# Reordering the seven-product FFN down-projection stage, its residual pieces and its PSUM layout

A Trainium2 kernel in Tile, reviewed for correctness before it was run.

## The reference

~~~python
import jax
import jax.numpy as jnp
from jax import lax
import numpy as np
D_MODEL = 1024
BATCH = 1
SEQ = 256
DEPTH = 1
HGRN_HEADS = 8
HGRN_DK = D_MODEL // HGRN_HEADS
HGRN_DV = D_MODEL // HGRN_HEADS
HGRN_CHUNK = 64
MOBA_HEADS = 8
MOBA_HD = D_MODEL // MOBA_HEADS
MOBA_BLOCK = 256
MOBA_TOPK = 3
MOBA_QCHUNK = 16
ROPE_THETA = 10000.0
D_FF = ((8 * D_MODEL + 3 * 256 - 1) // (3 * 256)) * 256
N_PROJ = 2 * HGRN_HEADS * HGRN_DK + 2 * HGRN_HEADS * HGRN_DV + 3 * MOBA_HEADS * MOBA_HD + 2 * D_MODEL
DN_ALPHA = (2.0 * DEPTH) ** 0.25
DN_BETA = (8.0 * DEPTH) ** -0.25
LN_EPS = 1e-5
RMS_EPS = 1e-6
kernel_name = 'hybrid_hgrn2_moba_deepnorm'
def layer_norm(x, w, b):
    xf = x.astype(jnp.float32)
    mu = jnp.mean(xf, axis=-1, keepdims=True)
    var = jnp.mean(jnp.square(xf - mu), axis=-1, keepdims=True)
    y = (xf - mu) * lax.rsqrt(var + LN_EPS) * w.astype(jnp.float32) + b.astype(jnp.float32)
    return y.astype(x.dtype)
def rms_norm(x, w):
    xf = x.astype(jnp.float32)
    y = xf * lax.rsqrt(jnp.mean(jnp.square(xf), axis=-1, keepdims=True) + RMS_EPS)
    return y * w.astype(jnp.float32)
def apply_rope(t):
    S, hd = t.shape[1], t.shape[-1]
    half = hd // 2
    inv_freq = ROPE_THETA ** (-jnp.arange(half, dtype=jnp.float32) / half)
    ang = jnp.arange(S, dtype=jnp.float32)[:, None] * inv_freq[None, :]
    cos = jnp.cos(ang)[None, :, None, :]
    sin = jnp.sin(ang)[None, :, None, :]
    tf = t.astype(jnp.float32)
    t1, t2 = tf[..., :half], tf[..., half:]
    return jnp.concatenate([t1 * cos - t2 * sin, t2 * cos + t1 * sin], axis=-1).astype(t.dtype)
def hgrn2_mixer(q, f_logit, inp, lb):
    B, S, H, dk = q.shape
    dv = inp.shape[-1]
    C = HGRN_CHUNK
    nc = S // C
    lb = lb.reshape(H, dk)
    z = f_logit.astype(jnp.float32)
    log_f = jnp.logaddexp(jnp.log(lb), jnp.log1p(-lb) + jax.nn.log_sigmoid(z))
    k = (1.0 - lb) * jax.nn.sigmoid(-z)
    qf = jax.nn.silu(q.astype(jnp.float32))
    v = inp.astype(jnp.float32)
    def to_chunks(t):
        return t.reshape(B, nc, C, H, t.shape[-1]).transpose(1, 0, 3, 2, 4)
    causal = jnp.tril(jnp.ones((C, C), dtype=bool))[:, :, None]
    def step(state, xs):
        qc, kc, vc, lfc = xs
        G = jnp.cumsum(lfc, axis=2)
        diff = G[:, :, :, None, :] - G[:, :, None, :, :]
        decay = jnp.exp(jnp.where(causal, diff, -jnp.inf))
        scores = jnp.einsum('bhtsd,bhtd,bhsd->bhts', decay, qc, kc)
        o = jnp.einsum('bhts,bhsv->bhtv', scores, vc) + jnp.einsum('bhtd,bhdv->bhtv', qc * jnp.exp(G), state)
        g_last = G[:, :, -1, :]
        new_state = jnp.exp(g_last)[..., None] * state + jnp.einsum(
            'bhsd,bhsv->bhdv', kc * jnp.exp(g_last[:, :, None, :] - G), vc)
        return new_state, o
    s0 = jnp.zeros((B, H, dk, dv), jnp.float32)
    _, o = lax.scan(step, s0, (to_chunks(qf), to_chunks(k), to_chunks(v), to_chunks(log_f)))
    return o.transpose(1, 0, 3, 2, 4).reshape(B, S, H, dv)
def moba_attention(q, k, v):
    B, S, H, hd = q.shape
    BLK = MOBA_BLOCK
    QC = MOBA_QCHUNK
    nb = -(-S // BLK)
    Sp = nb * BLK
    nq = S // QC
    topk = min(MOBA_TOPK, nb)
    scale = hd ** -0.5
    qh = q.transpose(0, 2, 1, 3)
    pad = ((0, 0), (0, 0), (0, Sp - S), (0, 0))
    kb = jnp.pad(k.transpose(0, 2, 1, 3), pad).reshape(B, H, nb, BLK, hd)
    vb = jnp.pad(v.transpose(0, 2, 1, 3), pad).reshape(B, H, nb, BLK, hd)
    k_mean = jnp.mean(kb.astype(jnp.float32), axis=3)
    gate = jnp.einsum('bhsd,bhnd->bhsn', qh.astype(jnp.float32), k_mean)
    own = jnp.arange(S) // BLK
    past = jnp.arange(nb)[None, :] < own[:, None]
    gate = jnp.where(past, gate, -jnp.inf)
    _, sel = lax.top_k(gate, topk)
    q_ch = qh.reshape(B, H, nq, QC, hd).transpose(2, 0, 1, 3, 4)
    sel_ch = sel.reshape(B, H, nq, QC, topk).transpose(2, 0, 1, 3, 4)
    gather = jax.vmap(jax.vmap(lambda blocks, ix: blocks[ix]))
    def attend(args):
        ci, qc, sc = args
        start = ci * QC
        qpos = start + jnp.arange(QC)
        ob = start // BLK
        kpos = ob * BLK + jnp.arange(BLK)
        k_own = lax.dynamic_index_in_dim(kb, ob, axis=2, keepdims=False)
        v_own = lax.dynamic_index_in_dim(vb, ob, axis=2, keepdims=False)
        k_sel = gather(kb, sc)
        v_sel = gather(vb, sc)
        s_sel = jnp.einsum('bhqd,bhqnkd->bhqnk', qc, k_sel).astype(jnp.float32) * scale
        valid = sc < (qpos // BLK)[:, None]
        s_sel = jnp.where(valid[..., None], s_sel, -jnp.inf).reshape(B, H, QC, topk * BLK)
        s_own = jnp.einsum('bhqd,bhkd->bhqk', qc, k_own).astype(jnp.float32) * scale
        s_own = jnp.where(kpos[None, :] <= qpos[:, None], s_own, -jnp.inf)
        p = jax.nn.softmax(jnp.concatenate([s_sel, s_own], axis=-1), axis=-1).astype(qc.dtype)
        p_sel = p[..., :topk * BLK].reshape(B, H, QC, topk, BLK)
        p_own = p[..., topk * BLK:]
        return (jnp.einsum('bhqnk,bhqnkd->bhqd', p_sel, v_sel)
                + jnp.einsum('bhqk,bhkd->bhqd', p_own, v_own))
    o = lax.map(attend, (jnp.arange(nq), q_ch, sel_ch))
    return o.transpose(1, 0, 3, 2, 4).reshape(B, S, H, hd)
def hybrid_layer(x, w_in, lb, hgrn_norm_w, w_branch_a, w_branch_b, b_gate, w_out,
                 ln1_w, ln1_b, w_ffn_in, w_ffn_down, ln2_w, ln2_b):
    B, S, D = x.shape
    proj = jnp.einsum('bsd,dn->bsn', x, w_in)
    sizes = (HGRN_HEADS * HGRN_DK, HGRN_HEADS * HGRN_DK, HGRN_HEADS * HGRN_DV, HGRN_HEADS * HGRN_DV,
             MOBA_HEADS * MOBA_HD, MOBA_HEADS * MOBA_HD, MOBA_HEADS * MOBA_HD, 2 * D_MODEL)
    offsets = np.cumsum(sizes)[:-1].tolist()
    hq, hf, hi, hg, mq, mk, mv, gate_logits = jnp.split(proj, offsets, axis=-1)
    o_a = hgrn2_mixer(hq.reshape(B, S, HGRN_HEADS, HGRN_DK), hf.reshape(B, S, HGRN_HEADS, HGRN_DK),
                      hi.reshape(B, S, HGRN_HEADS, HGRN_DV), lb)
    y_a = rms_norm(o_a, hgrn_norm_w.reshape(HGRN_HEADS, HGRN_DV)) * jax.nn.silu(
        hg.reshape(B, S, HGRN_HEADS, HGRN_DV).astype(jnp.float32))
    y_a = y_a.reshape(B, S, HGRN_HEADS * HGRN_DV).astype(x.dtype)
    q_b = apply_rope(mq.reshape(B, S, MOBA_HEADS, MOBA_HD))
    k_b = apply_rope(mk.reshape(B, S, MOBA_HEADS, MOBA_HD))
    y_b = moba_attention(q_b, k_b, mv.reshape(B, S, MOBA_HEADS, MOBA_HD)).reshape(B, S, MOBA_HEADS * MOBA_HD)
    z_a = jnp.einsum('bsc,cd->bsd', y_a, w_branch_a)
    z_b = jnp.einsum('bsc,cd->bsd', y_b, w_branch_b)
    g_a, g_b = jnp.split(jax.nn.sigmoid(gate_logits + b_gate), 2, axis=-1)
    mixed = jnp.einsum('bsc,cd->bsd', g_a * z_a + g_b * z_b, w_out)
    x = layer_norm(DN_ALPHA * x + mixed, ln1_w, ln1_b)
    h = jnp.einsum('bsd,df->bsf', x, w_ffn_in)
    h_gate, h_up = jnp.split(h, 2, axis=-1)
    y = jnp.einsum('bsf,fd->bsd', jax.nn.silu(h_gate) * h_up, w_ffn_down)
    return layer_norm(DN_ALPHA * x + y, ln2_w, ln2_b)
def setup_inputs(seed: int = 0) -> dict:
    key = jax.random.key(seed)
    ks = jax.random.split(key, 16)
    def nrm(k, shape, scale):
        return jax.random.normal(k, shape, jnp.float32) * scale
    d_a = HGRN_HEADS * HGRN_DV
    d_b = MOBA_HEADS * MOBA_HD
    return {
        'x': nrm(ks[0], (BATCH, SEQ, D_MODEL), 1.0),
        'w_in': nrm(ks[1], (DEPTH, D_MODEL, N_PROJ), D_MODEL ** -0.5),
        'lb_logits': nrm(ks[2], (DEPTH + 1, HGRN_HEADS * HGRN_DK), 0.1),
        'hgrn_norm_w': 1.0 + nrm(ks[3], (DEPTH, d_a), 0.02),
        'w_branch_a': nrm(ks[4], (DEPTH, d_a, D_MODEL), d_a ** -0.5),
        'w_branch_b': nrm(ks[5], (DEPTH, d_b, D_MODEL), d_b ** -0.5),
        'b_gate': nrm(ks[6], (DEPTH, 2 * D_MODEL), 0.1),
        'w_out': nrm(ks[7], (DEPTH, D_MODEL, D_MODEL), D_MODEL ** -0.5 * DN_BETA),
        'ln1_w': 1.0 + nrm(ks[8], (DEPTH, D_MODEL), 0.02),
        'ln1_b': nrm(ks[9], (DEPTH, D_MODEL), 0.02),
        'w_ffn_in': nrm(ks[10], (DEPTH, D_MODEL, 2 * D_FF), D_MODEL ** -0.5),
        'w_ffn_down': nrm(ks[11], (DEPTH, D_FF, D_MODEL), D_FF ** -0.5 * DN_BETA),
        'ln2_w': 1.0 + nrm(ks[12], (DEPTH, D_MODEL), 0.02),
        'ln2_b': nrm(ks[13], (DEPTH, D_MODEL), 0.02),
    }
def reference(x, w_in, lb_logits, hgrn_norm_w, w_branch_a, w_branch_b, b_gate, w_out,
              ln1_w, ln1_b, w_ffn_in, w_ffn_down, ln2_w, ln2_b):
    lower_bounds = jnp.cumsum(jax.nn.softmax(lb_logits.astype(jnp.float32), axis=0), axis=0)
    h = x
    for l in range(DEPTH):
        h = hybrid_layer(h, w_in[l], lower_bounds[l], hgrn_norm_w[l], w_branch_a[l], w_branch_b[l],
                         b_gate[l], w_out[l], ln1_w[l], ln1_b[l], w_ffn_in[l], w_ffn_down[l],
                         ln2_w[l], ln2_b[l])
    return h
_drawn_inputs = setup_inputs
def setup_inputs(seed=0):
    import zlib
    import numpy as np
    out = dict(_drawn_inputs(seed))
    spreads = {}
    factors = {'lb_logits': 8.0,
     'hgrn_norm_w': 24.97,
     'b_gate': 7.994,
     'ln1_w': 2.88,
     'ln1_b': 2.726,
     'ln2_w': 24.012,
     'ln2_b': 22.881,
     'w_branch_b': 3.19}
    for name, (base, spread) in spreads.items():
        noise = np.random.default_rng([zlib.crc32(name.encode()), seed]).standard_normal(out[name].shape)
        drawn = base * np.exp(spread * noise) if base else spread * noise
        out[name] = jnp.asarray(drawn.astype(out[name].dtype))
    for name, factor in factors.items():
        out[name] = (out[name] * factor).astype(out[name].dtype)
    return out
~~~

## The kernel before

This version passed the check below.

Parts that the change does not touch are left out, as marked.

~~~python
import math
from contextlib import ExitStack
import numpy as np
import concourse.bass as bass
import concourse.tile as tile
from concourse import mybir
from concourse._compat import with_exitstack
F32 = mybir.dt.float32
F32R = mybir.dt.float32r
U32 = mybir.dt.uint32
AF = mybir.ActivationFunctionType
ALU = mybir.AluOpType
PSUM = bass.MemoryType.PSUM
P = 128
T = 256
NT = T // P
D = 1024
KC = D // P
H = 8
FF = 2816
NF = FF // P
LEVELS = 7
ALPHA = 2.0 ** 0.25
LN_EPS = 1e-5
RMS_EPS = 1e-6
SCALE = P ** -0.5
NEG = -1e30
LOOKAHEAD = 3
GATES = (0, 1, 2, 3, )
PROJECTIONS = (0, 1, 2, 3, )
FIRST = ((768, 512), (768, 512), (1280,))
WARM = 10
EARLY = 4
HOLD_IN = 2
KQ = 8
KW = 16
PRODUCTS = (11, "u1", "u2", "u3", 22, "u4", 21)
GATE_PRODUCTS = (11, "u1", "u3", "u2", 21, 22, "u4")
GATES_BEHIND = (0, 2, 4, 5)
DOWN_ORDER = (0, 1, 3, 4, "a", 2, 6, 5)
DOWN_MIXES = (KQ, KW, NF - 2)
DOWN_GROUPS = ((0, 4), (8, 4), (16, 2))
SUMS_WITH = (2, 3, 4, 5, 6, 7, 8, 10, 9, 11, 12, 13, 14, 15, 23, 26,
             30, 32, 34, 36, 38, 39, 40, 41, 42, 43, 44, 45, 53, 54, 55, 57, 58, 59, 60, 61, 62, 64, 66, 68)
SUMS = (("u3", 12), ("u1", 11), ("u2", 11), ("u3", 22, "add"), ("u1", 12, "add"), ("u4", 21),
        ("u2", "u3", "add"), ("u4", "u2", "add"))
C_COS = 0
C_SIN = C_COS + T
C_CAUSAL = C_SIN + T
C_MASK = C_CAUSAL + 3 * P
C_END = C_MASK + LEVELS * P
ORDER = np.concatenate([np.arange(P), np.arange(T - 1, P - 1, -1)])
def shape_constants():
    c = np.zeros((P, C_END), np.float32)
    i = np.arange(P)
    c[:, C_CAUSAL:C_CAUSAL + P] = np.where(i[None, :] <= i[:, None], 0.0, NEG)
    c[:, C_CAUSAL + 2 * P:C_MASK] = np.where(i[None, :] >= i[:, None], 0.0, NEG)
    half = P // 2
    inv = np.float32(10000.0) ** (-np.arange(half, dtype=np.float32) / np.float32(half))
    ang = np.arange(T, dtype=np.float32)[:, None] * inv.astype(np.float32)[None, :]
    cos = np.cos(ang.astype(np.float64)).astype(np.float32)[ORDER].T
    sin = np.sin(ang.astype(np.float64)).astype(np.float32)[ORDER].T
    c[:, C_COS:C_COS + T] = np.concatenate([cos, cos], 0)
    c[:, C_SIN:C_SIN + T] = np.concatenate([-sin, sin], 0)
    for l in range(LEVELS):
        n = 2 ** l
        b, r = i >> (l + 1), (i >> l) & 1
        m = (b[:, None, None, None] == np.arange(64 // n)[None, None, :, None]) & \
            (r[:, None, None, None] == np.arange(2)[None, :, None, None]) & np.ones((1, 1, 1, n), bool)
        c[:, C_MASK + l * P:C_MASK + (l + 1) * P] = m.reshape(P, P)
    return np.concatenate([np.eye(P, dtype=np.float32), c], 1)
def plan():
    blocks, steps = [], []
    def block(*key):
        if key not in blocks:
            blocks.append(key)
        return blocks.index(key)
    def add(w, k0, kn, c0, n, held=False):
        steps.append((block(w, k0, kn, c0 if isinstance(c0, tuple) else (c0,), n), kn, held))
    def quarter(w, k0, c0, b, kn=KQ // 2):
        if isinstance(b, str):
            return w, k0, c0, b, kn
        i, j = divmod(b, 10)
        return block(w, k0 + (i - 1) * kn, kn, (c0 + (j - 1) * 512,), 512)
    def summed(*groups, ops=SUMS):
        return [(quarter(*g[:3], op[0], *g[3:]), quarter(*g[:3], op[1], *g[3:]), len(op) == 3)
                for op in ops for g in groups]
    def feat(w, c0, n):
        for c in range(c0, c0 + n, 256):
            add(w, 0, 8, c, 256)
    def tok(w, c0, n):
        for c in range(c0, c0 + n, 512):
            add(w, 0, 4, c, 512)
            add(w, 4, 4, c, 512)
    feat("w_in", 0, 1024)
    tok("w_in", 2048, 1024)
    feat("w_in", 8192, 1024)
    for n, b in enumerate(GATE_PRODUCTS):
        steps.append((quarter("w_in", 0, 3072, b), KQ // 2, False))
        if n in GATES_BEHIND:
            feat("w_in", 7168 + 256 * GATES_BEHIND.index(n), 256)
    for n, b in enumerate(GATE_PRODUCTS):
        steps.append((quarter("w_in", 0, 6144, b), KQ // 2, False))
        if n in GATES_BEHIND:
            i, c = divmod(GATES_BEHIND.index(n), 2)
# ... lines 106 to 111 left out
    for k in range(0, KC, 2):
        add("w_out", k, 2, 0, 1024)
    for j in range(0, EARLY, 2):
        for k in range(0, KC, 4):
            add("w_ffn_in", k, 4, (j * P, FF + j * P), 256, j < HOLD_IN)
    for j in range(EARLY, NF, 2):
        add("w_ffn_in", 0, 8, j * P, 256)
        add("w_ffn_in", 0, 8, FF + j * P, 256)
    for n in DOWN_ORDER:
        if n == "a":
            add("w_ffn_down", NF - 2, 2, 0, 1024)
            continue
        for k, kn in DOWN_GROUPS:
            steps.append((quarter("w_ffn_down", k, 0, PRODUCTS[n], kn), kn, False))
    sums = summed(("w_in", 0, 3072)) + summed(("w_in", 0, 6144), ops=SUMS[:5] + SUMS[6:7] + SUMS[5:6] + SUMS[7:]) + summed(*(("w_ffn_down", k, 0, kn) for k, kn in DOWN_GROUPS))
    return blocks, steps, sums
@with_exitstack
def hybrid_layer_kernel(ctx: ExitStack, tc, x, xw, vecs, wts, ln1_w, ln1_b, ln2_w, ln2_b, consts, out):
    nc = tc.nc
    pool = lambda name, bufs, **kw: ctx.enter_context(tc.tile_pool(name=name, bufs=bufs, **kw))
# ... lines 132 to 138 left out
    klp = scan.enter_context(tc.tile_pool(name="klp", bufs=1))
    hd2 = scan.enter_context(tc.tile_pool(name="hd2", bufs=2))
    mm = pool("mm", 4, space=PSUM)
    aux = pool("aux", 4, space=PSUM)
    def slot(name, dt=F32):
        return big.tile([P, 2048], dt, tag="s8", name=name)
    def r32(ap):
        return ap.bitcast(F32)
    class Pair:
        def __init__(self, name):
            self.parts = [slot(f"{name}{i}", F32R).rearrange("p (k u t) -> p k u t", k=KC // 2, u=2)
                          for i in range(2)]
        def __getitem__(self, key):
            u, ks, ts = key
            if isinstance(ks, int):
                i, ks = divmod(ks, KC // 2)
            else:
                i, k0 = divmod(ks.start, KC // 2)
                ks = slice(k0, k0 + ks.stop - ks.start)
            return self.parts[i][:, ks, u, ts]
        def both(self, k):
            i, k = divmod(k, KC // 2)
            return self.parts[i][:, k, :, :]
    class Part:
        def __init__(self, pair, u):
# ... lines 164 to 176 left out
    def split(dst_h, dst_l, src):
        nc.scalar.copy(dst_h, src)
        nc.vector.tensor_sub(dst_l, src, r32(dst_h))
    def ks_of(pieces):
        at = np.cumsum((0,) + tuple(pieces))
        return [slice(int(a), int(b)) for a, b in zip(at[:-1], at[1:])]
    def stage(pieces=None, eng=nc.vector):
# ... lines 184 to 188 left out
        src = source(at).rearrange("p (k c) -> p k c", k=k)
        view = lambda z: z[:, 0:src.shape[1] * src.shape[2]].rearrange("p (k c) -> p k c", k=k)
        home, tag = (late, "late") if state.get("four") and i % 4 == 0 else (wraw, "raw")
        raw = view(home.tile([P, 2048], F32, tag=tag, name=f"raw{i}"))
        if held:
            h, l = view(slot(f"wh{i}", F32R)), view(slot(f"wl{i}", F32R))
        else:
            h = view(whi.tile([P, 2048], F32R, tag="h", name=f"wh{i}"))
            l = view(wlo.tile([P, 2048], F32R, tag="l", name=f"wl{i}"))
        for ks in ks_of(pieces or (k,)):
            load = nc.sync.dma_start(raw[:, ks, :], src[:, ks, :])
            if i < EARLY:
                tc.keep_in_program_order(load)
            nc.scalar.copy(h[:, ks, :], raw[:, ks, :])
            yield
            eng.tensor_sub(l[:, ks, :], raw[:, ks, :], r32(h[:, ks, :]))
            yield
        ready.append((h, l))
        for _ in range(SUMS_WITH.count(i)):
            sum_weights(r32(l[:, 0, 0:1]))
    mark = cp.tile([P, 1], F32, tag="mark", name="mark")
    ticks = cp.tile([P, len(sums)], F32, tag="ticks", name="ticks")
    def sum_weights(behind):
        n = len(SUMS_WITH) - len(sums)
        dst, src, add = sums.pop(0)
        tick = ticks[:, n:n + 1]
        nc.vector.tensor_copy(tick, behind)
        tc.keep_in_program_order(nc.gpsimd.tensor_tensor(mark, tick, tick, op=ALU.add))
        more = dict(accum_op=ALU.add, max_dma_last_dim=2048) if add else {}
        tc.keep_in_program_order(nc.gpsimd.dma_start(source(dst), source(src), **more))
    def fetch(ahead=LOOKAHEAD):
        while state["next"] < len(loads) and len(ready) < 1 + ahead:
            list(stage())
        return ready.pop(0)
    def prefetch(n):
        for _ in range(n):
            list(stage())
    xTr = slot("xTr").rearrange("p (k t) -> p k t", k=KC)
    xP = Pair("xP")
    xTh, xTl = Part(xP, 0), Part(xP, 1)
    vec = cp.tile([P, 5 * H], F32, tag="vec", name="vec")
    ident = cp.tile([P, P], F32, tag="ident", name="ident")
    cst = klp.tile([P, C_END], F32, tag="cst", name="cst")
# ... lines 232 to 235 left out
    ones = klp.tile([P, P], F32R, tag="ones", name="ones")
    half = cp.tile([P, 4], F32, tag="half", name="half")
    nw = vec[:, 16:24]
    bg = vec[:, 24:40]
    lb = cp.tile([P, 2 * H], F32, tag="lb", name="lb")
    def lower_bounds():
        lbm = cp.tile([P, 4 * H], F32, tag="lbm", name="lbm")
# ... lines 243 to 245 left out
        lbe = cp.tile([P, 4 * H], F32, tag="lbe", name="lbe")
# ... lines 247 to 249 left out
        nc.vector.tensor_mul(lb[:, 0:H], lbe[:, 0:H], lbe[:, 3 * H:4 * H])
        nc.vector.tensor_scalar(lb[:, H:2 * H], lb[:, 0:H], -1.0, 1.0, op0=ALU.mult, op1=ALU.add)
    def feat_pair(name, ah=None, al=None, p=mm):
        ah, al = (xTh, xTl) if ah is None else (ah, al)
        wh, wl = fetch()
        ps = p.tile([P, 2, T], F32, tag="mm" if p is mm else "aux", name=name)
# ... lines 256 to 258 left out
    def wide_pair(name, p, tag, a, ahead=LOOKAHEAD):
        wh, wl = fetch(ahead)
        pss = []
        for f in range(2):
            ps = p.tile([P, 2, T], F32, tag=tag, name=f"{name}{f}")
            wcol = slice(f * P, (f + 1) * P)
            for k in range(KC):
                nc.tensor.matmul(ps, wh[:, k, wcol], a.both(k), start=(k == 0), stop=False)
                last = nc.tensor.matmul(ps[:, 0, :], wl[:, k, wcol], a[0, k, slice(0, T)],
                                        start=False, stop=(k == KC - 1))
            if state.get("kept") == 1 and f == 1:
                tc.keep_in_program_order(last)
            pss.append(ps)
        return pss
    def wide_sum(pss, dst):
        for f, z in enumerate(pss):
            nc.scalar.copy(dst[f], z[:, 1, :])
            nc.vector.tensor_add(dst[f], z[:, 0, :], dst[f])
    def block_product(ps, lh, ll, wh, wl, first=True, last=True):
        for k in range(KQ // 2):
            go = dict(skip_group_check=not (first and last))
            lead = nc.tensor.matmul(ps, lh[:, k, :], wh[:, k, :], start=first and k == 0, stop=False, **go)
            if k == 0 and state.get("kept") == 2:
                tc.keep_in_program_order(lead)
            nc.tensor.matmul(ps, lh[:, k, :], wl[:, k, :], start=False, stop=False, **go)
# ... lines 284 to 301 left out
    def first_k(k, pieces):
        raw = slot(f"first{k}")
        if k % 2 == 0:
            first[:] = [p.tile([P, 2048], F32R, tag=t, name=f"w{t}f{k}") for p, t in ((whi, "h"), (wlo, "l"))]
        h, l = [z[:, k % 2 * D:(k % 2 + 1) * D] for z in first]
        at = 0
        for n, c in enumerate(pieces):
            tc.keep_in_program_order(nc.sync.dma_start(raw[:, at:at + c], xw[:, k, at:at + c]))
            if n == 0:
# ... lines 311 to 316 left out
    first = []
    def feat_first(pss, k, wh, wl):
        for f0 in range(0, H, 4):
            for f in range(f0, f0 + 4):
                wcol = slice(f * P, (f + 1) * P)
                nc.tensor.matmul(pss[f], wh[:, wcol], xTh[:, k, :], start=(k == 0), stop=False)
                nc.tensor.matmul(pss[f], wh[:, wcol], xTl[:, k, :], start=False, stop=False)
                if k > 2:
                    nc.tensor.matmul(pss[f], wl[:, wcol], xTh[:, k, :], start=False, stop=(k == KC - 1))
            for f in range(f0, f0 + 4 if k < 3 else f0):
                wcol = slice(f * P, (f + 1) * P)
                nc.tensor.matmul(pss[f], wl[:, wcol], xTh[:, k, :], start=False, stop=False)
    def tok_chunk(name, evac):
        pss = [mm.tile([P, 512], F32, tag="mm", name=f"{name}_{t}") for t in range(NT)]
        for q in range(2):
            wh, wl = fetch()
            for t in range(NT):
                ts = slice(t * P, (t + 1) * P)
                for k in range(4):
                    kk = 4 * q + k
                    nc.tensor.matmul(pss[t], xTh[:, kk, ts], wh[:, k, :], start=(kk == 0), stop=False)
                    nc.tensor.matmul(pss[t], xTl[:, kk, ts], wh[:, k, :], start=False, stop=False)
                    nc.tensor.matmul(pss[t], xTh[:, kk, ts], wl[:, k, :], start=False, stop=(kk == KC - 1))
            yield
        for t in range(NT):
            evac(t, pss[t])
    halves = lambda z: z.rearrange("p (u h t) -> p u h t", u=NT, h=H)
    Fg, Kt, Qg = halves(slot("Fg")), halves(slot("Kt")), halves(slot("Qg"))
    by_half = lambda ps: ps.rearrange("p (u t) -> p u t", u=NT)
# ... lines 346 to 350 left out
    ET = mybir.EngineType
    with tc.manual_schedule(engines={ET.PE, ET.DVE, ET.Activation}):
        act = cp.tile([P, 2], F32, tag="act", name="act")
# ... lines 354 to 356 left out
        warm = aux.tile([P, P], F32, tag="aux", name="warm")
# ... lines 358 to 361 left out
        hf = [p.tile([P, T], F32, tag=t, name=f"hf{f}") for f, (p, t) in enumerate([(mm, "mm")] * 4 + [(aux, "aux")] * 4)]
# ... lines 363 to 370 left out
    for j in range(4):
# ... lines 372 to 375 left out
        sg = hd2.tile([P, 2, T], F32, tag="sg", bufs=3, name=f"sgq{j}")
# ... lines 377 to 400 left out
    def hgrn_steps():
# ... lines 402 to 407 left out
        for g in range(4):
            ps = aux.tile([P, 4, P], F32, tag="aux", name=f"sd{g}")
# ... lines 410 to 418 left out
        for l in range(LEVELS):
            n = 2 ** l
            nb = 64 // n
            KL = klp.tile([P, H, P], F32, tag="kl", name=f"kl{l}")
# ... lines 423 to 429 left out
            for g in range(2):
                ps = aux.tile([P, 4, P], F32, tag="aux", name=f"sc{l}_{g}")
# ... lines 432 to 453 left out
        SL = klp.tile([P, H, P], F32, tag="kl", name="SL")
        for g in range(2):
            ps = aux.tile([P, 4, P], F32, tag="aux", name=f"sc7_{g}")
# ... lines 457 to 463 left out
        for g in range(2):
            for u in range(NT):
                ps = aux.tile([P, 4, P], F32, tag="aux", name=f"o{g}{u}")
# ... lines 467 to 472 left out
                sq = hd2.tile([P, 4, P], F32, tag="sg", bufs=3, name=f"sq{g}{u}")
                st = sm.tile([P, 12], F32, tag="ost", name=f"ost{g}{u}")
# ... lines 475 to 483 left out
            for j in range(2):
                h0 = 4 * g + 2 * j
                pt = aux.tile([P, 2, T], F32, tag="aux", name=f"ot{g}{j}")
# ... lines 487 to 522 left out
    def quad_stage(name, ah, al, sh, sl, dst, final):
        plain = lambda t, k: (ah[:, k:k + KQ // 2, t * P:(t + 1) * P], al[:, k:k + KQ // 2, t * P:(t + 1) * P])
        mixed = lambda i: (sh[:, i], sl[:, i])
        b = [mm.tile([P, 512], F32, tag="mm", name=f"{name}{i}") for i in range(4)]
        p = hd2.tile([P, 512], F32, tag="sg", bufs=3, name=f"{name}p")
# ... lines 528 to 549 left out
        final(dst[:, 1, lo])
    def plain_copy(z, src=None):
        if src is not None:
            nc.scalar.copy(z, src)
    def gate_pair(g, name, b0, j, p=mm):
        cs = range(2 * j, 2 * j + 2)
        if g is gb or j in GATES:
# ... lines 557 to 573 left out
    state["kept"] = 2
    list(hg)
    state["kept"] = 0
    for t in range(NT):
        for ns in (lo, hi):
            nc.scalar.activation(hgs[:, t, ns], hgs[:, t, ns], AF.Silu)
    qT = slot("qT").rearrange("p (h t) -> p h t", h=H)
    kT = slot("kT").rearrange("p (h t) -> p h t", h=H)
    mv = slot("mv").rearrange("p (t d) -> p t d", t=NT)
    yb = Pair("yb")
    ybh, ybl = Part(yb, 0), Part(yb, 1)
    def rope_pair(nm, dst, j, p=mm):
        ps = feat_pair(f"m{nm}{j}", p=p)
        hs = slice(2 * j, 2 * j + 2)
        bc = lambda z: z[:, None, :].to_broadcast([P, 2, T])
        tmp = hd2.tile([P, 2, T], F32, tag="sg", bufs=3, name=f"rt{nm}{j}")
        scale = SCALE if nm == "q" else 1.0
        nc.scalar.mul(tmp[0:64], ps[64:P], scale)
        nc.scalar.mul(tmp[64:P], ps[0:64], scale)
        if nm == "q":
            nc.vector.scalar_tensor_tensor(dst[:, hs, :], ps, scale, bc(cos), op0=ALU.mult, op1=ALU.mult)
        else:
            nc.vector.tensor_mul(dst[:, hs, :], ps, bc(cos))
        nc.vector.tensor_mul(tmp, tmp, bc(sin))
        nc.vector.tensor_add(dst[:, hs, :], dst[:, hs, :], tmp)
    spares = []
    def spared(i):
        if not spares:
            spares.append(klp.tile([P, 2, 3 * P], F32, tag="kl", name="ms"))
        return spares[0][:, i, :]
    def moba_head(h):
        ps = mm.tile([P, 3 * P], F32, tag="mm", name=f"s{h}")
        nc.tensor.matmul(ps[:, 0:P], qT[:, h, 0:P], kT[:, h, 0:P], start=True, stop=True)
        nc.tensor.matmul(ps[:, P:3 * P], qT[:, h, P:T], kT[:, h, :], start=True, stop=True)
        s = hd2.tile([P, 3 * P], F32, tag="ms", name=f"ms{h}") if h % 4 < 2 else spared(h % 4 - 2)
        st = sm.tile([P, 8], F32, tag="st", bufs=4, name=f"st{h}")
        nc.vector.tensor_tensor(s, ps, causal, op=ALU.add)
        nc.vector.tensor_reduce(st[:, 2:3], s[:, 0:P], axis=mybir.AxisListType.X, op=ALU.max, negate=True)
        nc.vector.tensor_reduce(st[:, 3:4], s[:, P:3 * P], axis=mybir.AxisListType.X, op=ALU.max, negate=True)
        p = s
        nc.scalar.activation(p[:, 0:P], s[:, 0:P], AF.Exp, bias=st[:, 2:3], accum_out=st[:, 4:5])
# ... lines 615 to 619 left out
        pt = aux.tile([P, 3 * P], F32, tag="aux", name=f"pt{h}")
        for b in range(3):
            nc.tensor.transpose(pt[:, b * P:(b + 1) * P], p[:, b * P:(b + 1) * P], ident)
        pT = hd2.tile([P, P], F32, tag="pT", name=f"pT{h}")
        both = hd2.tile([P, 2, T], F32R, tag="sg", bufs=3, name=f"pTp{h}")
        pTh, pTl = both[:, 0, :], both[:, 1, :]
        split(pTh, pTl, pt[:, 0:T])
        nc.scalar.copy(pT, pt[:, T:3 * P])
        hd = slice(h * P, (h + 1) * P)
        po = aux.tile([P, T], F32, tag="aux", name=f"po{h}")
        nc.tensor.matmul(po, mvh[:, hd], pTh, start=True, stop=False)
        nc.tensor.matmul(po, mvl[:, hd], pTh, start=False, stop=False)
        nc.tensor.matmul(po, mvh[:, hd], pTl, start=False, stop=False)
        nc.tensor.matmul(po[:, P:T], mv[:, 1, hd], pT, start=False, stop=True)
        split(ybh[:, h, slice(0, T)], ybl[:, h, slice(0, T)], po)
        yield
# ... lines 636 to 644 left out
    for i, (nm, dst, j) in enumerate((("k", kT, 0), ("k", kT, 1), ("q", qT, 0), ("q", qT, 1))):
        next(values)
        rope_pair(nm, dst, j, aux)
        side.step((1, 1, 1, 1)[i])
    list(values)
    side.drain()
    mvp = slot("mvp", F32R).rearrange("p (i d) -> p i d", i=2)
    mvh, mvl = mvp[:, 0, :], mvp[:, 1, :]
    split(mvh, mvl, mv[:, 0, :])
    side.gens.append(moba_heads())
    for (nm, dst, j), n in ((("k", kT, 2), 1), (("q", qT, 2), 1), (("k", kT, 3), 1), (("q", qT, 3), 1)):
        rope_pair(nm, dst, j)
        side.step(n)
    for j in range(4):
        side.step()
        cs = slice(2 * j, 2 * j + 2)
        if j in PROJECTIONS:
            z = hd2.tile([P, 2, T], F32, tag="sg", bufs=3, name=f"za{j}s")
            wide_sum(wide_pair(f"za{j}", mm, "mm", yP[0]), [z[:, f, :] for f in range(2)])
        else:
            z = feat_pair(f"za{j}", yah[0], yal[0])
        nc.vector.tensor_mul(ga[:, cs, :], z, ga[:, cs, :])
# ... lines 667 to 672 left out
    kept = gate.tile([P, 2, 512], F32, tag="kept", name="kept")
    def zb_pair(j, ordered):
        z = kept[:, j % 2, :].rearrange("p (f t) -> p f t", f=2)
        more = stage() if ordered else iter(())
        wide_sum(wide_pair(f"zb{j}", mm, "mm", yb, 0 if ordered else LOOKAHEAD), [z[:, f, :] for f in range(2)])
        next(more, None)
        cs = slice(2 * j, 2 * j + 2)
        nc.vector.tensor_mul(gb[:, cs, :], z, gb[:, cs, :])
        nc.vector.tensor_add(ga[:, cs, :], ga[:, cs, :], gb[:, cs, :])
        next(more, None)
        split(mTh[:, cs, :], mTl[:, cs, :], ga[:, cs, :])
        list(more)
    for j in range(1):
        zb_pair(j, False)
    def bcast(name, w, b):
# ... lines 688 to 690 left out
        return t
    def rows_pass(parts, lhs, t, tiles, ktot, onto=False):
        ts = slice(t * P, (t + 1) * P)
        lh, ll = lhs
        for ps, n0 in parts:
            ns = slice(n0, n0 + ps.shape[1])
            for k0, wh, wl in tiles:
                for k in range(2):
                    kk = k0 + k
# ... lines 700 to 703 left out
    def layer_norm(name, t, parts, res, wb, r, store=None, made=()):
        stats = sm.tile([P, len(parts), 6], F32, tag="bst", name=f"{name}s{t}")
        for i, (ps, n0) in enumerate(parts):
            ns = slice(n0, n0 + ps.shape[1])
            if n0 // 512 in made:
                nc.vector.tensor_add(r[:, ns], r[:, ns], ps)
            else:
                nc.vector.scalar_tensor_tensor(r[:, ns], res[:, ns], ALPHA, ps, op0=ALU.mult, op1=ALU.add)
            nc.vector.bn_stats(stats[:, i, :], r[:, ns])
        ag = sm.tile([P, 4], F32, tag="bag", name=f"{name}a{t}")
        nc.vector.bn_aggr(ag[:, 0:2], stats)
        nc.vector.tensor_scalar(ag[:, 2:3], ag[:, 1:2], LN_EPS, None, op0=ALU.add)
        nc.gpsimd.tensor_tensor(ag[:, 3:4], ag[:, 2:3], half[:, 0:1], op=ALU.pow)
        halves = [slice(0, 512), slice(512, D)]
        for ns in halves:
            nc.vector.scalar_tensor_tensor(r[:, ns], r[:, ns], ag[:, 0:1], wb[:, 0, ns],
                                           op0=ALU.subtract, op1=ALU.mult)
        for ns in halves:
            nc.vector.scalar_tensor_tensor(r[:, ns], r[:, ns], ag[:, 3:4], wb[:, 1, ns],
                                           op0=ALU.mult, op1=ALU.add)
            if store is not None:
                nc.sync.dma_start(store[:, ns], r[:, ns])
    def row_parts(name, widths, n0=0):
        parts = []
        for i, (p, w) in enumerate(widths):
            parts.append((p.tile([P, w], F32, tag="aux" if p is aux else "mm", name=f"{name}{i}"), n0))
            n0 += w
        return parts
    xr = slot("xr").rearrange("p (t d) -> p t d", t=NT)
    nc.gpsimd.dma_start(xr, x.rearrange("(t p) d -> p t d", p=P))
    wb1 = bcast("wb1", ln1_w, ln1_b)
    x1 = slot("x1").rearrange("p (t d) -> p t d", t=NT)
    x1p = Pair("x1p")
    ah, al = [], []
    def more_a():
        i = len(ah)
        ah.append(slot(f"ah{i}", F32R).rearrange("p (k t) -> p k t", k=KC))
        al.append(slot(f"al{i}", F32R).rearrange("p (k t) -> p k t", k=KC))
    more_a()
    araw = [slot("araw0").rearrange("p (k t) -> p k t", k=KC)]
    def norm1(t):
        layer_norm("n1", t, pss[t], xr[:, t, :], wb1, x1[:, t, :])
    def norm1_transpose(t):
        ts = slice(t * P, (t + 1) * P)
        for g in range(2):
            ps = mm.tile([P, 4, P], F32, tag="mm", name=f"x1t{t}{g}")
            for a in range(4):
                k = 4 * g + a
                nc.tensor.transpose(ps[:, a, :], x1[:, t, k * P:(k + 1) * P], ident)
            ks = slice(4 * g, 4 * g + 4)
            split(x1p[0, ks, ts], x1p[1, ks, ts], ps)
    class FfnEarly:
        def __init__(self, t, j, first, second):
            self.t, self.j, self.w = t, j, (first, second)
            self.ts = slice(t * P, (t + 1) * P)
            self.ps = mm.tile([P, 2, 256], F32, tag="mm", name=f"fe{j}{t}")
# ... lines 760 to 766 left out
        def silu(self):
            self.sg = gate.tile([P, 256], F32, tag=f"sg{self.j % 4}", name=f"se{self.j}{self.t}")
            nc.scalar.activation(self.sg, self.ps[:, 0, :], AF.Silu)
            nc.vector.tensor_mul(self.sg, self.sg, self.ps[:, 1, :])
        def transpose(self):
            pt = aux.tile([P, 2, P], F32, tag="aux", name=f"fet{self.j}{self.t}")
            for a in range(2):
                nc.tensor.transpose(pt[:, a, :], self.sg[:, a * P:(a + 1) * P], ident)
            js = slice(self.j, self.j + 2)
            nc.scalar.copy(araw[0][:, js, self.ts], pt)
            if self.t == 0:
                split(ah[0][:, js, self.ts], al[0][:, js, self.ts], pt)
    lhs = (lambda kk: mTh[:, kk, :], lambda kk: mTl[:, kk, :])
    pss = [row_parts(f"wo{t}", [(aux, 512)] * 2) for t in range(NT)]
    with tc.manual_schedule(engines={ET.PE, ET.DVE, ET.Activation}):
        for j in range(1, 4):
            zb_pair(j, True)
        tiles = [(2 * q,) + fetch(0) for q in range(4)]
        for q in range(4):
            rows_pass(pss[0], lhs, 0, tiles[q:q + 1], KC)
        prefetch(1)
        norm1(0)
        prefetch(1)
        for q in range(4):
            if q == 3:
                norm1_transpose(0)
            rows_pass(pss[1], lhs, 1, tiles[q:q + 1], KC)
            if q in (0, 3):
                prefetch(1)
        early = [ready.pop(0) for _ in range(4)]
        e = [[FfnEarly(t, 2 * i, *early[2 * i:2 * i + 2]) for i in range(2)] for t in range(NT)]
        e[0][0].product(0)
        e[0][0].product(1)
# ... lines 800 to 818 left out
    def mixed_a(n):
        if n == 0:
            spare.extend(unit(slot(f"s{x}", F32R)) for x in "hl")
            spare.append(unit(gate.tile([P, 2048], F32R, tag="sb", name="sb")))
        kn = DOWN_GROUPS[n][1]
        if n == 2:
            third.extend(gate.tile([P, 2 * P], F32R, tag=f"sg{2 * i}", name=f"third{i}") for i in range(2))
        src = araw[n] if n < 2 else room.rearrange("p i f t -> p (i f) t")
        a = lambda t, i: src[:, i * kn:(i + 1) * kn, t * P:(t + 1) * P]
        s = kept.rearrange("p i c -> p (i c)")[:, 0:2 * kn * P].rearrange("p (i k t) -> p i k t", i=2, k=kn)
# ... lines 829 to 831 left out
            split(difference(n, m, 0), difference(n, m, 1), s[:, m])
        yield
        nc.vector.tensor_sub(s[:, 0], a(0, 0), s[:, 0])
        nc.vector.tensor_sub(s[:, 1], a(0, 1), s[:, 0])
        for m in range(2):
            split(difference(n, m + 2, 0), difference(n, m + 2, 1), s[:, m])
        yield
    third = []
    def difference(n, m, part):
        if m == 0:
            return (ah, al)[part][n][:, 0:DOWN_GROUPS[n][1], P:T]
        if n == 0:
            return spare[part][:, m]
        if n == 1:
            return spare[part][:, 0] if m == 1 else spare[2][:, 2 * part + m - 2]
        if m == 3:
            return third[part].rearrange("p (k t) -> p k t", k=2)
        return (ah, al)[part][n][:, 5 + m, :].rearrange("p (k t) -> p k t", k=2)
    state["four"] = True
    room = slot("room").rearrange("p (i f t) -> p i f t", i=4, f=2)
    for j in range(EARLY, NF, 2):
        n = j // 2 % 2
        both = []
        if j in DOWN_MIXES:
            mixing = mixed_a(DOWN_MIXES.index(j))
        for i, (nm, p, tag) in enumerate([("g", mm, "mm"), ("u", aux, "aux")]):
            pss = wide_pair(f"f{nm}{j}", p, tag, x1p)
            s = room[:, 2 * i + n if j < NF - 2 else 2 + i, :, :]
            for f, ps in enumerate(pss):
                nc.scalar.copy(s[:, f, :], ps[:, 1, :])
                nc.vector.tensor_add(s[:, f, :], ps[:, 0, :], s[:, f, :])
            if i == 0:
                nc.scalar.activation(s, s, AF.Silu)
            both.append(s)
            if j in DOWN_MIXES:
                next(mixing)
        i, k = divmod(j, KC)
        if i == len(ah):
            more_a()
        if j == KQ:
            araw.append(slot("araw1").rearrange("p (k t) -> p k t", k=KC))
        a = araw[i][:, k:k + 2, :] if j < KW else both[0]
        nc.vector.tensor_mul(a, both[0], both[1])
        ts = slice(0, P) if k < (KQ // 2 if j < KW else 2) else slice(0, T)
        split(ah[i][:, k:k + 2, ts], al[i][:, k:k + 2, ts], a[:, :, ts])
    pss = [row_parts("wd0", [(aux, 512)] * 2), row_parts("wd1", [(aux, 512), (aux, 256), (mm, 256)])]
    lhs = (lambda kk: ah[kk // KC][:, kk % KC, :], lambda kk: al[kk // KC][:, kk % KC, :])
    lo, hi = slice(0, 512), slice(512, D)
    wb2 = bcast("wb2", ln2_w, ln2_b)
    def quad_product(n, parts, n0=0):
        go = dict(skip_group_check=n > 4)
        for i, (_, kn) in enumerate(DOWN_GROUPS):
            wh, wl = fetch(0)
            plain = lambda t, h: [z[i][:, h * kn:(h + 1) * kn, t * P:(t + 1) * P] for z in (ah, al)]
            mixed = lambda m: [difference(i, m, part) for part in range(2)]
            lh, ll = (plain(0, 0), mixed(0), mixed(2), mixed(1), mixed(3), plain(1, 1), plain(0, 1))[n]
            for ps, p0 in parts:
                ns = slice(p0 - n0, p0 - n0 + ps.shape[1])
                for k in range(kn):
                    end = n < 5 and i == 2 and k == kn - 1
                    nc.tensor.matmul(ps, lh[:, k, :], wh[:, k, ns], start=n < 5 and i + k == 0, stop=False, **go)
                    nc.tensor.matmul(ps, lh[:, k, :], wl[:, k, ns], start=False, stop=False, **go)
                    nc.tensor.matmul(ps, ll[:, k, :], wh[:, k, ns], start=False, stop=end, **go)
            if i < 2:
                list(stage())
    p, f, g = kept[:, 0, :], kept[:, 1, :], room[:, 0, :, :].rearrange("p f t -> p (f t)")
    pieces = []
    def residual():
        if pieces:
            t, ns, piece, op = pieces.pop(0)
            nc.vector.scalar_tensor_tensor(x1[:, t, ns], x1[:, t, ns], ALPHA, piece, op0=ALU.mult, op1=op)
    with tc.manual_schedule(engines={ET.PE, ET.DVE, ET.Activation}):
        for n in DOWN_ORDER:
            if n == "a":
                tiles = [(NF - 2,) + fetch(0)]
                for t in range(NT):
                    rows_pass(pss[t], lhs, t, tiles, NF, True)
            elif n == 2:
                px = mm.tile([P, 512], F32, tag="mm", name="px")
                quad_product(n, [(px, 0)])
            else:
                u, v = ((0, 0), (1, 1), None, (1, 0), (0, 1), (1, 0), (0, 0))[n]
                quad_product(n, pss[u][:1] if v == 0 else pss[u][1:], 512 * v)
            if n in (0, 1, 3):
                for ps, p0 in pss[u][:1] if v == 0 else pss[u][1:]:
                    nc.scalar.copy((p, f, None, g)[n][:, p0 % 512:p0 % 512 + ps.shape[1]], ps)
            elif n == 2:
                nc.vector.tensor_sub(p, p, px)
                nc.vector.tensor_sub(f, f, p)
                nc.vector.tensor_add(g, g, p)
                pieces.extend(((0, hi, f, ALU.add), (1, lo, p, ALU.add), (1, hi, g, ALU.subtract)))
            list(stage())
            if n == 6:
                for _ in range(3):
                    residual()
                layer_norm("n2", 0, pss[0], x1[:, 0, :], wb2, x1[:, 0, :], store=out[0:P, :], made=(1,))
        layer_norm("n2", 1, pss[1][1:] + pss[1][:1], x1[:, 1, :], wb2, x1[:, 1, :], store=out[P:T, :], made=(0, 1))
_INS = ['x', 'xw', 'vecs', 'wts', 'ln1_w', 'ln1_b', 'ln2_w', 'ln2_b', 'consts']
def kernel(**inputs):
    import concourse.bacc as _bacc
    from concourse.bass_utils import run_bass_kernel_spmd as _run
    given = {name: np.asarray(a) for name, a in inputs.items()}
    x = given['x'][0][ORDER]
    given['x'] = x
    given['xw'] = np.concatenate([x.T, given['w_in'][0][:, D:2 * D]], 1).reshape(KC, P, -1).transpose(1, 0, 2)
    given['vecs'] = np.concatenate([given[n].reshape(-1, P) for n in ('lb_logits', 'hgrn_norm_w', 'b_gate')]).T
    given['consts'] = shape_constants()
    given['wts'] = np.stack([
        np.concatenate([given[w][0][k0 * P:(k0 + kn) * P, c:c + n] for c in c0], 1)
        .reshape(kn, P, -1).transpose(1, 0, 2).reshape(P, -1)[:, np.arange(2048) % (kn * n * len(c0))]
        for w, k0, kn, c0, n in plan()[0]])
    nc = _bacc.Bacc("TRN2", target_bir_lowering=False, num_devices=1)
    arrays, args = {}, []
    for name in _INS:
        a = np.ascontiguousarray(given[name])
        arrays[f"in_{name}_dram"] = a
        args.append(nc.dram_tensor(f"in_{name}_dram", a.shape, mybir.dt.from_np(a.dtype), kind="ExternalInput").ap())
    args.append(nc.dram_tensor("out_0_dram", (T, D), F32, kind="ExternalOutput").ap())
    with tile.TileContext(nc, schedule_with_timeline_sim=True) as tc:
        hybrid_layer_kernel(tc, *args)
    r = _run(nc, [arrays], core_ids=[0])
    got = np.empty((1, T, D), np.float32)
    got[0, ORDER] = r.results[0]["out_0_dram"]
    return got
~~~

## The change

The change reorders the block products of the final `w_ffn_down` stage so that `px` and the combinations built from it are ready early, and the residual additions spread over later products instead of bunching before the first layer norm. Row block 0 finishes sooner, so its layer norm and store overlap the remaining products of row block 1. The second row block now uses two full aux banks, with `halved` splitting only the last K group of product 5 and the last layer norm into 256-column pieces. The weight staging around the leftover K chunk moves between its two row passes.

~~~diff
--- before.py
+++ after.py
@@ -36,9 +36,9 @@
 KW = 16
 PRODUCTS = (11, "u1", "u2", "u3", 22, "u4", 21)
 GATE_PRODUCTS = (11, "u1", "u3", "u2", 21, 22, "u4")
 GATES_BEHIND = (0, 2, 4, 5)
-DOWN_ORDER = (0, 1, 3, 4, "a", 2, 6, 5)
+DOWN_ORDER = (0, 1, 2, 4, "a", 6, 3, 5)
 DOWN_MIXES = (KQ, KW, NF - 2)
 DOWN_GROUPS = ((0, 4), (8, 4), (16, 2))
 SUMS_WITH = (2, 3, 4, 5, 6, 7, 8, 10, 9, 11, 12, 13, 14, 15, 23, 26,
              30, 32, 34, 36, 38, 39, 40, 41, 42, 43, 44, 45, 53, 54, 55, 57, 58, 59, 60, 61, 62, 64, 66, 68)
@@ -873,20 +873,22 @@
         a = araw[i][:, k:k + 2, :] if j < KW else both[0]
         nc.vector.tensor_mul(a, both[0], both[1])
         ts = slice(0, P) if k < (KQ // 2 if j < KW else 2) else slice(0, T)
         split(ah[i][:, k:k + 2, ts], al[i][:, k:k + 2, ts], a[:, :, ts])
-    pss = [row_parts("wd0", [(aux, 512)] * 2), row_parts("wd1", [(aux, 512), (aux, 256), (mm, 256)])]
+    pss = [row_parts("wd0", [(aux, 512)] * 2), row_parts("wd1", [(aux, 512)] * 2)]
     lhs = (lambda kk: ah[kk // KC][:, kk % KC, :], lambda kk: al[kk // KC][:, kk % KC, :])
     lo, hi = slice(0, 512), slice(512, D)
     wb2 = bcast("wb2", ln2_w, ln2_b)
+    def halved(parts):
+        return [(ps[:, c:c + 256], p0 + c) for ps, p0 in parts for c in (0, 256)]
     def quad_product(n, parts, n0=0):
         go = dict(skip_group_check=n > 4)
         for i, (_, kn) in enumerate(DOWN_GROUPS):
             wh, wl = fetch(0)
             plain = lambda t, h: [z[i][:, h * kn:(h + 1) * kn, t * P:(t + 1) * P] for z in (ah, al)]
             mixed = lambda m: [difference(i, m, part) for part in range(2)]
             lh, ll = (plain(0, 0), mixed(0), mixed(2), mixed(1), mixed(3), plain(1, 1), plain(0, 1))[n]
-            for ps, p0 in parts:
+            for ps, p0 in halved(parts) if n == 5 and i == 2 else parts:
                 ns = slice(p0 - n0, p0 - n0 + ps.shape[1])
                 for k in range(kn):
                     end = n < 5 and i == 2 and k == kn - 1
                     nc.tensor.matmul(ps, lh[:, k, :], wh[:, k, ns], start=n < 5 and i + k == 0, stop=False, **go)
@@ -903,30 +905,33 @@
     with tc.manual_schedule(engines={ET.PE, ET.DVE, ET.Activation}):
         for n in DOWN_ORDER:
             if n == "a":
                 tiles = [(NF - 2,) + fetch(0)]
-                for t in range(NT):
-                    rows_pass(pss[t], lhs, t, tiles, NF, True)
+                rows_pass(pss[0], lhs, 0, tiles, NF, True)
+                list(stage())
+                rows_pass(pss[1], lhs, 1, tiles, NF, True)
             elif n == 2:
                 px = mm.tile([P, 512], F32, tag="mm", name="px")
                 quad_product(n, [(px, 0)])
             else:
                 u, v = ((0, 0), (1, 1), None, (1, 0), (0, 1), (1, 0), (0, 0))[n]
-                quad_product(n, pss[u][:1] if v == 0 else pss[u][1:], 512 * v)
+                quad_product(n, pss[u][v:v + 1], 512 * v)
             if n in (0, 1, 3):
-                for ps, p0 in pss[u][:1] if v == 0 else pss[u][1:]:
-                    nc.scalar.copy((p, f, None, g)[n][:, p0 % 512:p0 % 512 + ps.shape[1]], ps)
-            elif n == 2:
+                nc.scalar.copy((p, f, None, g)[n], pss[u][v][0])
+            if n == 2:
                 nc.vector.tensor_sub(p, p, px)
                 nc.vector.tensor_sub(f, f, p)
+                pieces.extend(((0, hi, f, ALU.add), (1, lo, p, ALU.add)))
+            if n == 3:
                 nc.vector.tensor_add(g, g, p)
-                pieces.extend(((0, hi, f, ALU.add), (1, lo, p, ALU.add), (1, hi, g, ALU.subtract)))
-            list(stage())
+                pieces.append((1, hi, g, ALU.subtract))
+            if n != "a":
+                list(stage())
+            if n != 2:
+                residual()
             if n == 6:
-                for _ in range(3):
-                    residual()
                 layer_norm("n2", 0, pss[0], x1[:, 0, :], wb2, x1[:, 0, :], store=out[0:P, :], made=(1,))
-        layer_norm("n2", 1, pss[1][1:] + pss[1][:1], x1[:, 1, :], wb2, x1[:, 1, :], store=out[P:T, :], made=(0, 1))
+        layer_norm("n2", 1, pss[1][1:] + halved(pss[1][:1]), x1[:, 1, :], wb2, x1[:, 1, :], store=out[P:T, :], made=(0, 1))
 _INS = ['x', 'xw', 'vecs', 'wts', 'ln1_w', 'ln1_b', 'ln2_w', 'ln2_b', 'consts']
 def kernel(**inputs):
     import concourse.bacc as _bacc
     from concourse.bass_utils import run_bass_kernel_spmd as _run
~~~

## The check

The check is the build for the chip, then a run in the instruction-level simulator with its race detector on. The run must end, and the outputs must be finite and agree with the reference within bounds. The ways it can end:

A. it passes
B. a data race: two accesses to the same memory (SBUF, PSUM or DRAM) that nothing orders, a PSUM bank conflict among them
C. a semaphore race: a wait that different increments can meet, or an increment or clear that is not ordered with a wait and can change what the wait sees
D. deadlock or hang: instructions wait on each other for ever, whether the build finds the cycle, the simulator stops, or the run times out
E. NaN or inf turns up in an output or on the way
F. wrong values: finite, but they differ from the reference by more than the check allows
G. a read of memory that was never written or still holds another tile's data, or an access out of bounds
H. the build refuses the kernel: no space, an operand or instruction that the hardware rules do not allow, or a check of the builder such as low-precision accumulation
I. the chip stops the program with an error

## The review, before the run

**Bank history of the four accumulators (most risk).** The target table is `((0, 0), (1, 1), None, (1, 0), (0, 1), (1, 0), (0, 0))[n]`. Products 0, 1, 4 and 3 open `pss[0][0]`, `pss[1][1]`, `pss[0][1]` and `pss[1][0]`, through `start=n < 5 and i + k == 0`. Products 6 and 5 only add. Step "a" adds K chunks 20 and 21 to all four through `rows_pass(..., NF, True)`.

- Old order `(0, 1, 3, 4, "a", 2, 6, 5)`: all the accumulators are open before "a".
- New order `(0, 1, 2, 4, "a", 6, 3, 5)`: products 0, 1, 2 and 4 have opened `pss[0][0]`, `pss[1][1]`, `px` and `pss[0][1]`. `pss[1][0]` is not open.

`rows_pass(pss[1], lhs, 1, tiles, NF, True)` still covers both parts of `pss[1]`. For `pss[1][0]` this becomes the first write of the tile. The start line of `rows_pass` is not shown, but onto-mode with kk = 20 and 21 must add without a start, or the old version would have wiped its products. As the Trainium skill's PSUM page says, such a matmul adds wherever an earlier matmul left the written bit set. The bank last held a finite aux tile.

Product 3 then runs into the same tile. Its first matmul has n = 3 and i + k = 0, so `start=True`: it clears the bits and overwrites. Whatever "a" left there is discarded, and nothing adds it again. Product 5 brings only its own three K groups (4 + 4 + 2 chunks per half, so chunks 0 to 19).

The quarter of row block 1, columns 0:512, therefore loses chunks 20 and 21 of 22. That is 2/22 of the contraction, roughly 0.3 of the standard deviation of y there. `layer_norm("n2", 1, ...)` takes its mean and variance over the whole row, so columns 512:1024 of these 128 tokens shift too. `ln2_w` of about 24 scales the error up.

Dropping the start on product 3 would not help. `g` is copied from `pss[1][0]` after product 3 and must hold that product alone, so "a" has to follow product 3 for this quarter.

**Stale data.** The "a" matmuls may add onto another tile's bytes in `pss[1][0]`. The simulator could refuse this as a stale read. If it treats a matmul output only as a write, the bytes are overwritten by product 3 and no NaN survives.

**Group check.** The existing "a" call already adds to closed groups, so it very likely skips the check. Product 3 opens and closes an ordinary group.

**Residual algebra.** After product 2, `p` and `f` are final and two pieces are queued. They are consumed after 4 and "a". Product 3 forms `g + p`, queues `(1, hi, g, ALU.subtract)` and consumes it at once. All three precede the layer norm that lists their half in `made`. Safe.

**Row block 0.** Both banks are open before "a", and product 6 follows it. `made=(1,)` matches the one piece. Safe.

**PSUM space.** Two plus two aux tiles fill the four slots. `px` takes one of four mm slots. Safe.

**`halved`.** Slices of 256 columns at offsets 0 and 256; `ns` uses `ps.shape[1]`, and `n0 // 512` gives 0 for both. The stats tile follows `len(parts)`. Mixed 512/256 chunks were already used. DVE reads of a half share a bank with PE writes, and Tile orders same-bank accesses.

**Weight order.** `plan` and the consumer both iterate `DOWN_ORDER`. u2 is needed earlier, but the sums are issued by staged step 68 and the down stage starts at about step 72. The DMA dependency holds the load.

**Staging inside "a".** One tile is consumed and one staged, as before. The new tile may wait for the "a" tile, but `rows_pass(pss[1], ...)` does not wait on that staging, so there is no cycle.

Least trust: step "a" adding into `pss[1][0]` before product 3 starts it.

Chances: A 2%, B 1%, C 1%, D 2%, E 4%, F 63%, G 22%, H 4%, I 1%.

Forecast: F

## The result

The version read memory that it had not written, or went out of bounds.

~~~text
RuntimeError: Attempt to read data for psum tensor wd10_4238 (id: 172) accessed memory that's potentially conflicting with
  - fu201_4206 (line 263, id: 169)
~~~

## Why

**Which access is refused.** `row_parts("wd1", [(aux, 512)] * 2)` names its tiles with `f"{name}{i}"`, so `wd10` is `pss[1][0]`: row block 1, columns 0:512. The other tile, `fu201`, comes from `wide_pair(f"f{nm}{j}", p, tag, x1p)` with nm = "u", j = 20 and f = 1. It is the last aux tile of the FFN loop.

**The order of events.** The new order is `DOWN_ORDER = (0, 1, 2, 4, "a", 6, 3, 5)`. The target table sends product 0 to `wd00`, product 1 to `wd11`, product 4 to `wd01` and product 3 to `wd10`. Product 2 goes to `px` in the mm pool. Each of these opens its tile with `start=n < 5 and i + k == 0`.

Before "a", products 0, 1, 2 and 4 have run, so `wd10` has not been written. Step "a" then calls `rows_pass(pss[1], lhs, 1, tiles, NF, True)`. Its outer loop is `for ps, n0 in parts`, so its first matmul goes to `wd10`.

The matmul lines of `rows_pass` are left out. In the version that passed, "a" had to add to open accumulators, so with `onto` it must issue no start.

**Why an add is a read here.** The aux pool has four slots. The last four aux tiles before this stage are the two of `fu18` and the two of `fu20`. The four down tiles are first written in the order `wd00`, `wd11`, `wd01`, `wd10`. The fourth falling to the slot of `fu201` fits the message.

`fu201` was `[P, 2, T]`, 512 fp32 columns, all written by matmuls. The written bits are therefore set in every column of `wd10`. The Trainium skill's page on PSUM says that a matmul without the first flag adds where the bit is set. The add needs the old value, which still belongs to `fu201`, and the simulator stops.

**A second fault behind it.** Had the run gone on, product 3 would have opened `wd10` with `start=True` and discarded the contribution of "a". K chunks 20 and 21 would be missing from that quarter. No run shows this.

**Smallest repair (not run).** Put product 3 before "a": `DOWN_ORDER = (0, 1, 2, 4, 3, "a", 6, 5)`. All four accumulators are then opened by a start before "a" adds.

- The copy into `g` still follows product 3 and precedes "a", so it holds that product alone.
- The three pieces are taken after 4, 3 and "a", ahead of both layer norms.
- `plan()` iterates the same tuple, so the weight blocks follow.
- "a" cannot instead move behind product 3 in its new place, because product 6 is followed at once by the layer norm of row block 0.

A start or a zero fill for `wd10` inside "a" would only remove the stale read, since product 3's start would still discard the result. Dropping product 3's start would put "a" into `g`.

**Lines with no part in it.** `halved`, the two-bank layout of `wd1`, the moved `list(stage())` and the new residual schedule do not cause the early add.

**Not settled.** The message names tiles, not the instruction. `wd10` has no other access before product 3, which would write all of it, so the first matmul of "a" on it is the only candidate. Whether the repaired order passes the rest of the check is open.

## On a chip

Yes, though by a different route: the add onto the old bytes would raise nothing, and product 3's start would then overwrite the bank, so the stale data vanishes together with K chunks 20 and 21. Row block 1 would come out wrong but finite, silently. This rests on the code's `start` flags and on the PSUM page of the Trainium skill; no chip run is shown.

## The review in hindsight

The review found the cause: step "a" adding into `pss[1][0]` before product 3 starts it. It then chose F and left G at 22%.

The step that went wrong is "The simulator could refuse this as a stale read. If it treats a matmul output only as a write, the bytes are overwritten by product 3 and no NaN survives." The second branch, which the forecast followed, goes against the review's own earlier sentence that such a matmul "adds wherever an earlier matmul left the written bit set". An add reads its target.

One more count would have closed it. The aux tiles of `wide_pair` are `[P, 2, T]`, 512 columns written by matmuls, so the bits are set across the whole reused bank and the read is certain. That read happens during "a", before any output exists to compare, so it comes ahead of the wrong values.

The accounting of the lost chunks 20 and 21 follows from the code and remains a real second fault. The remark that dropping product 3's start would spoil `g` is also right.

## What to carry to other kernels

When a change reorders products that share accumulators, list for each PSUM tile its first matmul in the new order and check that this one carries the start. A matmul without a start in a reused bank, where nothing has yet written the new tile, adds wherever earlier matmuls left the written bits set, so it reads the earlier tile's data and the simulator stops there. A later start on the same elements also throws away whatever was added to them before it, so silencing the stale read alone leaves wrong sums.
